# A change to a kernel

A Trainium2 kernel in raw Bass. Each change is traced through the code before it is run; then its result is given, and at the end why.

## The inputs

From the reference program:

~~~python
D_MODEL = 1024
BATCH = 1
SEQ = 512
DEPTH = 2
DEC_BATCH = 8
DEC_SEQ = 4
PAST_LEN = 2048
PAGE_SIZE = 128
N_AB = (DEPTH + 1) // 2
N_C = DEPTH // 2
CONV_W = D_MODEL // 2
CONV_K = 3
N_HEADS = 8
NOPE_DIM = 64
ROPE_DIM = 32
V_DIM = 64
KV_RANK = 256
Q_RANK = 384
ROPE_THETA = 10000.0
ATTN_SCALE = (NOPE_DIM + ROPE_DIM) ** -0.5
Q_BLOCK = 128
MIX_WIDTH_AB = CONV_W + N_HEADS * V_DIM
IN_AB = 3 * CONV_W + Q_RANK + KV_RANK + ROPE_DIM
CHUNK = 128
GMLP_WIDTH = D_MODEL
GMLP_GROUPS = 8
GMLP_GROUP_W = GMLP_WIDTH // GMLP_GROUPS
D_FF = 4 * D_MODEL
PLE_DIM = 256
EPS = 1e-6
kernel_name = 'hybrid_conv_mla_gmlp_decoder_step'
~~~

The reference program's inputs, by name, type and shape:

~~~text
x_prompt: float32 [1, 512, 1024]
x_sample: float32 [8, 4, 1024]
cache_ckv: float32 [1, 160, 128, 256]
cache_kpe: float32 [1, 160, 128, 32]
state_conv: float32 [1, 8, 2, 512]
page_table: int32 [8, 16]
p_prompt: float32 [2, 1, 512, 256]
p_sample: float32 [2, 8, 4, 256]
norm_mix: float32 [2, 1024]
w_in_ab: float32 [1, 1024, 2208]
conv_w: float32 [1, 3, 512]
q_norm: float32 [1, 384]
w_uq: float32 [1, 384, 768]
kv_norm: float32 [1, 256]
w_uk: float32 [1, 256, 8, 64]
w_uv: float32 [1, 256, 8, 64]
w_out_ab: float32 [1, 1024, 1024]
w_in_c: float32 [1, 1024, 2048]
v_norm: float32 [1, 1024]
w_s: float32 [1, 8, 128, 128]
b_s: float32 [1, 8, 128]
w_out_c: float32 [1, 1024, 1024]
norm_ffn: float32 [2, 1024]
w_ff1: float32 [2, 1024, 4096]
w_ff2: float32 [2, 4096, 1024]
norm_ple: float32 [2, 1024]
w_ple_gate: float32 [2, 1024, 1024]
w_ple: float32 [2, 256, 1024]
norm_f: float32 [1024]
~~~

## The kernel

This version passes the check below. Parts that the changes do not touch are left out, as marked.

~~~python
from contextlib import ExitStack
import numpy as np
import concourse.bass as bass
from concourse import mybir
P = 128
D = 1024
KD = D // P
TP, NB, TD = 512, 8, 4
TS = NB * TD
T = TP + TS
TH = T // 2
CW, H, NOPE, ROPE, VD, R, QR = 512, 8, 64, 32, 64, 256, 384
# ... lines 13 to 16 left out
UNIT = 2048
SLOTS = 4
U_INAB, N_INAB = 0, 9
U_OUTAB = U_INAB + N_INAB
U_FFN = [U_OUTAB + 4, 0]
# ... lines 22 to 28 left out
T_COL = [0, 1, 3, 4, 6, 7]
# ... lines 30 to 47 left out
T_G = {name: T_SP + i for i, name in enumerate(sum(SPATIAL.values(), []))}
# ... lines 49 to 51 left out
T_PLE = [{name: T_PP[l] + i for i, name in enumerate(PLE_TILES)} for l in range(2)]
PLE_AT = {(0, 2): "p1", (0, 3): "norm", (0, 4): "p2", (0, 5): "p3", (0, 6): "p4",
          (1, 0): "p5", (1, 1): "p6", (1, 2): "p7", (1, 3): "g2", (1, 5): "g3"}
H_OUTAB = 0
H_FFN = [8, 0]
H_GATE = [16, 0]
H_OUTC = 24
# ... lines 59 to 86 stand in the diff
STEP_AT = {n: (c, part) for c, steps in CONV_STEPS.items() for n, part in steps.items()}
def item(n):
    pair, r = divmod(n, 8)
    return 2 * pair + r % 2, r // 2
ORDER = P1, P3, P2, P6, P5, P7, P4 = range(7)
READ = [P2, P6, P3, P7, P5, P4]
# ... lines 93 to 95 left out
G_GATE = [G_FFN[0] + 32, 0]
# ... lines 97 to 103 left out
def unit_of(g):
    return g + U_OUTAB + sum(g >= first for first in (G_GATE[0], G_GATE[0] + 1, G_INC, G_GATE[1], G_GATE[1] + 1))
def group_of(u):
    if u >= U_OUTAB and u not in TILE_UNITS:
        return u - U_OUTAB - sum(u > t for t in TILE_UNITS)
def done(g, product):
    return 7 * g + product + 1
def slot_of(t):
    if t < T_OUTAB:
        return 2 if t == T_N0 else (0, 1, 3)[(t - (t > T_N0)) % 3]
    for l in range(2):
        if t == T_PLE[l]["g6"]:
            return (7 * (G_GATE[l] + 1) + P3) % BANKS // 2
# ... lines 117 to 122 left out
def ring_of(u):
    return RING_OF.get(u, u % SLOTS)
def build(nc, a):
# ... lines 126 to 130 left out
    with ctx:
        def sb(name, shape, dt=F):
            return ctx.enter_context(nc.sbuf_tensor(name, shape, dt))
        def sem(name):
            return ctx.enter_context(nc.semaphore(name))
        h = sb("h", [P, KD, T])
        A = sb("A", [P, KD, T])
        B = sb("B", [P, KD, T])
        XIN, HID = (A, B), (B, A)
        ring = sb("ring", [P, SLOTS, UNIT])
# ... lines 141 to 143 left out
        rstd = sb("rstd", [P, T])
        arena = sb("arena", [P, 27432])
        stage = arena[:, 0:9792].rearrange("p (c t) -> p c t", c=18)
        attw = arena[:, 9792:16192]
        S = arena[:, 16192:26432]
# ... lines 149 to 182 left out
        stg = arena[:, 15936:18112].rearrange("p (c t) -> p c t", c=4)
# ... lines 184 to 226 left out
        N1, N2 = slice(0, TH), slice(TH, T)
        quarter = lambda u, i, j: ring[:, u % SLOTS, :].rearrange("p (c j i m) -> p c j i m", c=4, j=2, i=2)[:, :, j, i, :]
        wsum = lambda g, n: S[:, 2048 * (1 - g % 2):2048 * (1 - g % 2) + 2048].rearrange("p (n c m) -> p n c m", n=4, c=4)[:, n - 1]
        work = lambda n: S[:, 4096 + TH * n:4096 + TH * n + TH]
        c22_of, c21_of = (lambda j: rbuf[:, j % 2, N1]), (lambda j: rbuf[:, j % 2, N2])
        p1_of, c11_of, c12_of = (lambda g: work(g % 2)), (lambda g: work(2 + g % 2)), (lambda g: work(4 + g % 2))
        quarters = lambda g, j: (c11_of(g), c12_of(g), c22_of(j), c21_of(j))
        u2, u3, u4, c2 = work(6), work(7), work(8), work(9)
        sum_at = lambda base, n: arena[:, base + TH * n:base + TH * n + TH]
        SUMS = (lambda n, c: sum_at(4 * TH * c, n)), (lambda n, c: sum_at(16 * TH + 4 * TH * c, n))
# ... lines 237 to 248 stand in the diff
        c_out = lambda g: {"P2": c_tile(g, 0, N1), "P3": c_tile(g, 0, N2), "P4": c_tile(g, 1, N1), "P5": c_tile(g, 1, N2)}
        XT_IN, XT_OUT = SUMS[1], SUMS[0]
        XT_GATE = SUMS
        bank = lambda g, n: psum[:, (7 * g + n) % BANKS, 0:TH]
        slot = lambda t: psum[:, 2 * slot_of(t):2 * slot_of(t) + 2, :]
        halves = lambda x: x.rearrange("p (a t) -> p a t", a=2)
        pv = lambda t: slot(t)[:, :, 0:TH]
# ... lines 256 to 278 left out
        psum_full = sem("psum_full")
        psum_free = sem("psum_free")
        x_ready = sem("x_ready")
# ... lines 282 to 288 left out
        act_x = sem("act_x")
        dve_x = sem("dve_x")
        conv_done = sem("conv_done")
        conv_x = sem("conv_x")
        conv_wsum = sem("conv_wsum")
        conv_prod = sem("conv_prod")
# ... lines 295 to 300 stand in the diff
        pnorm = sem("pnorm")
        pt_full = sem("pt_full")
        pt_ready = sem("pt_ready")
        y_full = sem("y_full")
        y_free = sem("y_free")
        ql_ready = sem("ql_ready")
# ... lines 307 to 314 left out
        v_used = sem("v_used")
# ... lines 316 to 360 left out
        def _(sp):
            def unit(u):
                if u >= U_OUTAB + 4:
                    if group_of(u - SLOTS) is not None:
                        sp.wait_ge(prod, done(group_of(u - SLOTS), P4))
                    else:
                        sp.wait_ge(psum_full, tiles_through(u - SLOTS))
                sp.dma_start(ring[:, ring_of(u), :], a["weights"][u]).then_inc(w_loaded[u % SLOTS], 16)
            xT = a["xT"].rearrange("(k p) t -> p k t", p=P)
            for i in range(4):
                sp.dma_start(h[:, 2 * i:2 * i + 2, :], xT[:, 2 * i:2 * i + 2, :]).then_inc(x_loaded[i], 16)
                if i == 0:
                    sp.dma_start(gains[:], a["gains"]).then_inc(gains_loaded, 16)
                    sp.dma_start(ring[:, 0, 0:UNIT // 2], a["weights"][0][:, 0:UNIT // 2]).then_inc(w_first, 16)
                elif i == 1:
                    sp.dma_start(ring[:, 0, UNIT // 2:], a["weights"][0][:, UNIT // 2:]).then_inc(w_loaded[0], 16)
# ... lines 377 to 386 left out
            sp.wait_ge(psum_full, T_COL[1] + 1)
            unit(4)
            sp.wait_ge(psum_full, T_COL[3] + 1)
            unit(3)
# ... lines 391 to 415 left out
            unit(5)
# ... lines 417 to 419 left out
            unit(6)
# ... lines 421 to 423 left out
            unit(7)
# ... lines 425 to 427 left out
            unit(8)
            keys(14)
            keys(15)
            sp.wait_ge(conv_prod, 35)
            unit(U_OUTAB)
            sp.wait_ge(sc_full, 24)
            x_again(0)
            x_again(1)
            sp.wait_ge(conv_prod, 42)
            unit(U_OUTAB + 1)
            sp.wait_ge(conv_added, len(C_ADDS))
            unit(U_OUTAB + 2)
            unit(U_OUTAB + 3)
            sp.wait_ge(conv_done, 1)
            sp.dma_start(a["convp"].rearrange("p c t -> p (c t)"), ctails[:, 0:8]).then_inc(stored, 16)
            sp.dma_start(a["convs"].rearrange("p c b t -> p (c b t)"), ctails[:, 8:72]).then_inc(stored, 16)
            sp.wait_ge(sc_full, NPR)
            x_again(2)
            x_again(3)
            for u in range(U_FFN[0], U_PLE[0]):
                unit(u)
            sp.dma_start(pemb[:], a["pemb"][0]).then_inc(pemb_loaded, 16)
            for u in range(U_PLE[0], U_FFN[1]):
                unit(u)
                if u == U_INC:
                    sp.wait_ge(psum_full, T_PLE[0]["norm"])
# ... lines 454 to 458 left out
            for u in range(U_FFN[1], U_PLE[1]):
                unit(u)
            sp.wait_ge(stored, 80)
            sp.dma_start(pemb[:], a["pemb"][1]).then_inc(pemb_loaded, 16)
            for u in range(U_PLE[1], N_UNITS):
                unit(u)
            def store(m, half):
                sp.dma_start(a["yT"][m * P:(m + 1) * P, half], A[:, m, half]).then_inc(stored, 16)
            for m in range(KD):
                sp.wait_ge(dve_half, m + 1)
                store(m, N1)
            for m in range(KD):
                sp.wait_ge(dve_x, 6 + m)
                store(m, N2)
            sp.wait_ge(stored, 80 + 32 * KD)
        @block.gpsimd
        def _(pool):
# ... lines 476 to 480 left out
            pool.tensor_tensor(vidx[:, 0, :], vidx[:, 0, :], vidx[:, 1, :], ALU.add).then_inc(vidx_step, 1)
            pool.wait_ge(vidx_step, 2)
            rows = a["rows"].rearrange("o (i t) r -> (o i) (t r)", t=2)
            def gather(s):
                for bb in range(4):
                    pool.indirect_dma_start(
                        v_buf(v_slot(s), bb), None, rows,
                        bass.IndirectOffsetOnAxis(ap=vidx[:, 0, 4 * s + bb:4 * s + bb + 1], axis=0))\
                        .then_inc(v_loaded[v_slot(s)], 16)
            steps = [0]
            def step(ins):
# ... lines 492 to 515 stand in the diff
                step(pool.tensor_tensor(s[1], X[:, 2 * c + 1, N2], s[0], ALU.subtract))
                step(pool.tensor_tensor(s[3], X[:, 2 * c + 1, N1], s[1], ALU.subtract))
                step(pool.tensor_tensor(s[2], X[:, 2 * c + 1, N2], X[:, 2 * c, N2], ALU.subtract))
                pool.nop().then_inc(xt_ready, 1)
            def gates(l):
                for c in range(3):
                    pool.wait_ge(x_ready, 8 * (2 + 3 * l) + 2 * c + 2)
                    token_sums(XIN[l], XT_GATE[l], c)
            gates(0)
            for g in range(6):
                if g == 4:
                    pool.wait_ge(dve_x, 5)
                    token_sums(A, XT_OUT, 0)
                    token_sums(A, XT_OUT, 1)
                pool.wait_ge(mixed_ready, g + 1)
                pool.wait_ge(act_x, 5 + 16 + 4 * (g // 2) + 2 * (g % 2) + 2)
                pool.tensor_tensor(A[:, g, :], A[:, g, :], sq[:, g % 2, :], ALU.mult).then_inc(mix_ready, 1)
                pool.wait_ge(mix_ready, g + 1)
            token_sums(A, XT_OUT, 2)
            gates(1)
        @block.tensor
        def _(pe):
# ... lines 538 to 540 left out
            def ones_tile(t, chunks):
                free(t)
                for n, c in enumerate(chunks):
                    for i in range(2):
                        last = pe.matmul(slot(t)[:, i, 0:TH], ones[:], c[:, TH * i:TH * i + TH],
                                         start=n == 0, stop=n == len(chunks) - 1)
                last.then_inc(psum_full, 1)
            def tile(t, lhs, x, ks, x_sem=None, x_base=0, q=None, q_tiles=0, q_x=0):
# ... lines 549 to 552 left out
                for k in range(ks):
                    if x_sem is not None:
                        pe.wait_ge(x_sem, x_base + k + 1 if q is None or not q_x else q * q_x + (x_base + k + 1))
                    for i in range(2):
                        w = lhs(k)
                        last = pe.matmul(slot(t)[0:w.shape[-1], i, 0:TH], w, x[:, k, TH * i:TH * i + TH],
                                         start=k == 0, stop=k == ks - 1)
                last.then_inc(psum_full, 1)
# ... lines 561 to 569 left out
            def bank_free(g, n):
                if 7 * g + n >= BANKS:
# ... lines 572 to 574 left out
                    else:
                        pe.wait_ge(dve_read, 6 * gb + READ.index(nb) + 1)
# ... lines 577 to 617 left out
            def ple(l):
# ... lines 619 to 622 left out
                def some(name, j=None):
# ... lines 624 to 629 left out
                    else:
# ... lines 631 to 634 left out
                        if name == "g6":
                            pe.wait_ge(dve_read, 6 * (G_GATE[l] + 1) + READ.index(P3) + 1)
                        if name == "g7":
                            free(T_PLE[l][name])
                            for i in range(2):
# ... lines 640 to 642 left out
                                end.then_inc(half_full if i == 0 else psum_full, 1)
# ... lines 644 to 660 left out
            def last_gates():
                t6, t7, v = T_PLE[1]["g6"], T_PLE[1]["g7"], U_PLE[1] + 4
                wg = ring[:, v % SLOTS, :].rearrange("p (k m) -> p k m", k=KD)
                def half_tile(t, i, ks):
                    for k in ks:
                        end = pe.matmul(slot(t)[:, i, 0:TH], wg[:, k, (t - t6) * P:(t - t6 + 1) * P],
                                        XIN[1][:, k, TH * i:TH * i + TH], start=k == 0, stop=k == KD - 1)
                    return end
                def sums(i, x, start, stop):
                    for b in range(3):
                        n = P if b < 2 else TH - 2 * P
                        end = pe.matmul(half_sums(i, b)[0:n], x[:, TH * i + P * b:TH * i + P * b + n],
                                        ones[:, 0:4], start=start, stop=stop)
                    return end
                def spread(i):
                    pe.wait_ge(diag_ready, i + 1)
                    pe.matmul(psum[:, B_SPREAD[i], 0:TH], ones[:], rstd[:, TH * i:TH * i + TH],
                              start=True, stop=True).then_inc(spread_full, 1)
                pe.wait_ge(w_loaded[v % SLOTS], 16 * (v // SLOTS + 1))
                pe.wait_ge(dve_read, 6 * (G_GATE[1] + 1) + READ.index(P3) + 1)
# ... lines 681 to 684 left out
                half_tile(t6, 1, range(KD)).then_inc(psum_full, 1)
# ... lines 686 to 691 left out
                half_tile(t7, 1, range(KD - 1, KD)).then_inc(psum_full, 1)
# ... lines 693 to 697 left out
            def in_ab(n):
                u = n // 2
                w = ring[:, ring_of(u), :].rearrange("p (k m) -> p k m", k=KD)
                def lhs(k):
                    if n == 0 and k == 0:
                        pe.wait_ge(w_first, 16)
                    elif n == 0 and k == 4 or n and n % 2 == 0 and k == 0:
                        pe.wait_ge(w_loaded[u % SLOTS], 16 * (u // SLOTS + 1))
                    return w[:, k, (n % 2) * P:(n % 2 + 1) * P]
                tile(T_COL[n], lhs, A, KD, x_ready, 0)
            def conv_product(g, p):
                u = 3 + g
                w, x = {"P1": (c_quarter(u, 0, 0), lambda c: A[:, 2 * c, N1]),
                        "P2": (c_quarter(u, 0, 1), lambda c: A[:, 2 * c + 1, N1]),
                        "P3": (c_sum(g, 3), lambda c: A[:, 2 * c + 1, N2]),
                        "P4": (c_quarter(u, 1, 1), lambda c: c_xs(3, c)),
                        "P5": (c_sum(g, 1), lambda c: c_xs(0, c)),
                        "P6": (c_sum(g, 2), lambda c: c_xs(1, c)),
                        "P7": (c_sum(g, 0), lambda c: c_xs(2, c))}[p]
                at = CONV_ORDER.index((g, p))
# ... lines 718 to 724 stand in the diff
                    pe.wait_ge(conv_copied, at - 1)
                for c in range(4):
                    last = pe.matmul(psum[:, 2 + at % 2, 0:TH], w[:, c, :], x(c), start=c == 0, stop=c == 3)
                last.then_inc(conv_prod, 1)
            in_ab(0)
            in_ab(1)
# ... lines 731 to 738 left out
            t, w = T_COL[5], ring[:, ring_of(2), :].rearrange("p (k m) -> p k m", k=KD)
            free(t)
            for k in range(KD):
                for i in range(2):
                    last = pe.matmul(slot(t)[64 * i:64 * i + 64, 0, 0:TH], w[:, k, P:P + 64], A[:, k, TH * i:TH * i + TH],
                                     start=k == 0, stop=k == KD - 1)
            last.then_inc(psum_full, 1)
# ... lines 746 to 764 left out
            def keys_up(m):
# ... lines 766 to 770 left out
                last.then_inc(psum_full, 1)
# ... lines 772 to 830 left out
            def values_pair(s):
# ... lines 832 to 843 left out
                last.then_inc(v_used, 1)
# ... lines 845 to 849 left out
            for i in range(4):
# ... lines 851 to 855 left out
                last.then_inc(psum_full, 1)
# ... lines 857 to 860 left out
            def paged(n):
                k, step = divmod(n, 4)
# ... lines 863 to 878 left out
            def out_first(product_n, cs):
                lhs, x, c_sem, x_at = {P1: (quarter(U_OUTAB, 0, 0), lambda c: B[:, 2 * c, N1], None, None),
# ... lines 881 to 886 left out
            for n in range(NPR + 2):
# ... lines 888 to 906 left out
                if n == 31:
                    pe.wait_ge(w_loaded[U_OUTAB % SLOTS], 16 * (U_OUTAB // SLOTS + 1))
# ... lines 909 to 952 left out
            def spatial(name):
# ... lines 954 to 979 left out
                last.then_inc(psum_full, 1)
# ... lines 981 to 998 left out
        def _(act):
            def norm_chunk(n, h_base, X, m):
                if h_base is not None:
                    act.wait_ge(h_done, h_base + m + 1)
                act.activation(X[:, m, :], h[:, m, :], ACT.Copy, scale=gain(n, m)).then_inc(x_ready, 1)
# ... lines 1004 to 1008 left out
            def norm_in(n, h_base, last_reader, X):
                if last_reader:
                    act.wait_ge(psum_full, last_reader)
# ... lines 1012 to 1016 left out
            def copy_p1(g):
                act.wait_ge(prod, done(g, P1))
                if g >= 2:
                    act.wait_ge(dve_read, 6 * (g - 2) + READ.index(P6) + 1)
                act.activation(p1_of(g), bank(g, P1), ACT.Copy).then_inc(p1_read, 1)
            def up_group(l, g, f, j):
# ... lines 1023 to 1025 left out
                act.activation(HID[l][:, 2 * j, N1], c11_of(f), ACT.Square).then_inc(hid11_ready, 1)
# ... lines 1027 to 1029 left out
                act.activation(HID[l][:, 2 * j, N2], c12_of(f), ACT.Square).then_inc(hid12_ready, 1)
# ... lines 1031 to 1041 left out
            def last_chunks(n, h_base, X):
                act.wait_ge(h_done, h_base + 8)
                for m in (6, 7):
                    act.activation(X[:, m, :], h[:, m, :], ACT.Copy, scale=gain(n, m)).then_inc(x_ready, 1)
# ... lines 1046 to 1054 left out
            def gates(l):
                def emb(m):
                    t = T_PLE[l][f"p{m}"]
                    act.wait_ge(psum_full, t + 1)
# ... lines 1059 to 1100 left out
            def last_gates(sigmoid, chunk):
                def squared(m, half):
                    act.activation(sq[:, m % 2, half], h[:, m, half], ACT.Square).then_inc(half_squared, 1)
                def scaled(m, half):
                    act.activation(A[:, m, half], h[:, m, half], ACT.Copy, scale=gain(6, m)).then_inc(half_scaled, 1)
# ... lines 1106 to 1123 left out
                act.activation(rbuf[:, 0, N1], psum[:, B_SPREAD[0], 0:TH], ACT.Copy).then_inc(spread_copied, 1)
# ... lines 1125 to 1133 left out
            for m in range(8):
                if m % 2 == 0:
                    act.wait_ge(x_loaded[m // 2], 16)
                act.activation(A[:, m, :], h[:, m, :], ACT.Copy, scale=gain(0, m)).then_inc(x_ready, 1)
# ... lines 1138 to 1142 left out
            def qkv_square(i):
                act.wait_ge(psum_free, max(T_COL[i] + 1, i + 2))
# ... lines 1145 to 1153 left out
            def rotary_copy(c):
                act.wait_ge(psum_full, T_ROT[c] + 1)
                act.activation(halves(rot_at[c]), pv(T_ROT[c]), ACT.Copy).then_inc(rot_copied, 1)
            def conv_copy(g, p):
                act.wait_ge(conv_prod, conv_done_at(g, p))
                if p in c_part:
                    if g:
                        act.wait_ge(conv_added, C_ADDS.index((g - 1, {"P1": "u2", "P6": "c12", "P7": "c2"}[p])) + 1)
                    out = c_part[p]
                else:
                    free = {2: (1, 1), 3: (2, 3), 4: (3, 4), 5: (5, 5)}.get(g)
                    if free:
                        act.wait_ge(conv_read, free[p in ("P4", "P5")])
                    out = c_out(g)[p]
                act.activation(out, psum[:, 2 + CONV_ORDER.index((g, p)) % 2, 0:TH], ACT.Copy).then_inc(conv_copied, 1)
            def keys_odd(c):
                act.wait_ge(psum_full, T_UK + c + 1)
# ... lines 1171 to 1227 left out
            def gelu(j, n):
# ... lines 1229 to 1231 left out
                act.activation(dst[:, 2 * (j % 4) + n // 2, (N1, N2, N2, N1)[n]], src, ACT.Gelu).then_inc(act_x, 1)
# ... lines 1233 to 1254 left out
        def _(dve):
            full = lambda t: dve.wait_ge(psum_full, t + 1)
            chain = sem("dve_chain")
# ... lines 1258 to 1262 left out
            def sum_sq(n, m):
                dve.wait_ge(sq_ready, 8 * n + m + 1)
                if m:
                    dve.wait_ge(sum_step, 8 * n + m)
                    dve.tensor_tensor(ssum[:], ssum[:], sq[:, m % 2, :], ALU.add).then_inc(sum_step, 1)
                else:
                    dve.tensor_copy(ssum[:], sq[:, 0, :]).then_inc(sum_step, 1)
            def norm_root(n, t, x, width):
                full(t)
                dve.tensor_scalar(halves(x), pv(t), 1.0 / width, EPS, ALU.mult, ALU.add).then_inc(var_ready, 1)
                dve.wait_ge(var_ready, n + 1)
                dve.nop().then_inc(psum_free, 1)
# ... lines 1275 to 1277 left out
            def weight_sums(g, part):
                u = unit_of(g)
                if part == 0:
                    dve.wait_ge(w_loaded[u % SLOTS], 16 * (u // SLOTS + 1))
                    if g >= 2:
                        dve.wait_ge(prod, done(g - 2, P4))
                    link(dve.tensor_tensor(wsum(g, 1), quarter(u, 1, 0), quarter(u, 1, 1), ALU.add))
                    link(dve.tensor_tensor(wsum(g, 2), wsum(g, 1), quarter(u, 0, 0), ALU.subtract))
                else:
                    dve.tensor_tensor(wsum(g, 3), quarter(u, 0, 0), quarter(u, 1, 0), ALU.subtract)
                    link(dve.tensor_tensor(wsum(g, 4), quarter(u, 0, 1), wsum(g, 2), ALU.subtract))
                    dve.nop().then_inc(wsum_ready, 1)
            def token_sums(X, XS, c, ready, t0=0, t1=TH):
# ... lines 1291 to 1296 left out
                if ready is not None:
                    dve.nop().then_inc(ready, 1)
            def add_up(out, g, n, more, freed=True):
                ins = dve.tensor_tensor(out, bank(g, n), more, ALU.add)
                if freed:
                    ins.then_inc(dve_read, 1)
                    dve.wait_ge(dve_read, 6 * g + READ.index(n) + 1)
                else:
                    link(ins)
            def combine(g, c11, c12, take11, take12, take22, take21, mid=None, c22=None, c21=None, hook=None):
# ... lines 1307 to 1313 left out
                dve.wait_ge(prod, done(g, P2))
# ... lines 1315 to 1317 left out
                dve.wait_ge(prod, done(g, P6))
# ... lines 1319 to 1322 left out
                dve.wait_ge(prod, done(g, P5))
# ... lines 1324 to 1327 left out
                dve.wait_ge(prod, done(g, P7))
# ... lines 1329 to 1334 left out
                dve.wait_ge(prod, done(g, P4))
# ... lines 1336 to 1338 left out
            def up_group(l, g, f, j, mid=None):
                X = HID[l]
                def square(half):
                    link(dve.scalar_tensor_tensor(X[:, 2 * j + 1, half], c2, 0.0, c2, ALU.max, ALU.mult))
                    dve.nop().then_inc(hid2_ready, 1)
                if f >= 2:
                    dve.wait_ge(hid12_ready, f - 1)
                combine(g, c11_of(f), c12_of(f), lambda: dve.nop().then_inc(c11_ready, 1),
                        lambda: dve.nop().then_inc(c12_ready, 1), lambda: square(N2), lambda: square(N1), mid)
# ... lines 1348 to 1350 left out
            def down_group(l, g, j):
                def add(m, half, x):
# ... lines 1353 to 1356 left out
            def project(g, h_base, n, l):
                def add(m, half, x):
                    link(dve.tensor_tensor(h[:, m, half], h[:, m, half], x, ALU.add))
                for j in range(4):
# ... lines 1361 to 1366 left out
                    dve.nop().then_inc(h_done, 2)
                    if j:
                        sum_sq(n, 2 * j - 2)
                        sum_sq(n, 2 * j - 1)
                        dve.wait_ge(x_ready, 8 * (1 + 3 * l) + 2 * j)
                        token_sums(XIN[l], XT[l], j - 1, xt_ready)
                dve.wait_ge(x_ready, 8 * (1 + 3 * l) + 8)
# ... lines 1374 to 1376 left out
            def scale(l):
                t = T_PP[l] - 1
                full(t)
                dve.tensor_scalar(halves(rstd[:]), pv(t), 1.0 / D, EPS, ALU.mult, ALU.add).then_inc(scale_ready, 1)
                dve.wait_ge(scale_ready, 2 * l + 1)
                dve.nop().then_inc(psum_free, 1)
                dve.reciprocal(rstd[:], rstd[:]).then_inc(scale_ready, 1)
                dve.wait_ge(scale_ready, 2 * l + 2)
            def ffn(l, n):
                for q in range(4):
# ... lines 1387 to 1389 left out
                    for j in range(4):
                        g = G_FFN[l] + 8 * q + 4 + j
                        down_group(l, g, j)
                        if q == 3:
                            dve.nop().then_inc(h_done, 2)
# ... lines 1395 to 1397 left out
                dve.wait_ge(x_ready, 8 * n + 8)
# ... lines 1399 to 1402 left out
            def ple(l, n_root, n):
                def scaled_quarter(j, i):
                    x = quarters(G_GATE[l] + j, j)[i]
                    link(dve.tensor_tensor(x, x, rstd[:, (N1, N2, N2, N1)[i]], ALU.mult))
                    dve.nop().then_inc(gate_in, 1)
# ... lines 1408 to 1412 left out
                def scaled_tile(m, x):
                    t = T_PLE[l][f"g{m}"]
                    full(t)
                    dve.tensor_tensor(halves(x), pv(t), halves(rstd[:]), ALU.mult).then_inc(gate_in, 1)
                    dve.wait_ge(gate_in, 13 * l + {2: 6, 3: 9, 6: 11, 7: 12}[m])
                    dve.nop().then_inc(psum_free, 1)
# ... lines 1419 to 1423 left out
                def add_h(m):
                    dve.wait_ge(h_done, H_GATE[l] + m - 7)
                    dve.tensor_tensor(h[:, m, :], h[:, m, :], pp[l][:, m, :], ALU.add).then_inc(h_done, 1)
# ... lines 1427 to 1462 left out
                for j, take, hook in ((0, first, None), (1, second, between)):
                    c11, c12, c22, c21 = quarters(G_GATE[l] + j, j)
                    combine(G_GATE[l] + j, c11, c12, lambda: take(0), lambda: take(1), lambda: take(2), lambda: take(3),
                            c22=c22, c21=c21, hook=hook)
                sum_sq(n, 3)
                if l == 0:
                    dve.wait_ge(x_ready, 8 * n + 2)
# ... lines 1470 to 1476 left out
                if l == 0:
                    dve.wait_ge(x_ready, 8 * n + 6)
# ... lines 1479 to 1483 left out
                for i, half in enumerate((N1, N2)):
# ... lines 1485 to 1488 left out
                    dve.tensor_tensor(x[:, half], slot(t)[:, i, 0:TH], rstd[:, half], ALU.mult).then_inc(gate_in, 1)
                    dve.wait_ge(gate_in, 13 * l + 12 + i)
                    if i:
                        dve.nop().then_inc(psum_free, 1)
                    dve.wait_ge(gate_out, 13 * l + 12 + i)
                    link(dve.tensor_tensor(pp[l][:, 7, half], pp[l][:, 7, half], x[:, half], ALU.mult))
                    link(dve.tensor_tensor(h[:, 7, half], h[:, 7, half], pp[l][:, 7, half], ALU.add))
                dve.nop().then_inc(h_done, 1)
                if l == 0:
                    dve.wait_ge(x_ready, 32)
# ... lines 1499 to 1503 left out
            norm_root(0, T_N0, rstd[:], D)
            def scaled(n, out):
                full(T_COL[n])
                dve.tensor_tensor(halves(out), pv(T_COL[n]), halves(rstd[:]), ALU.mult).then_inc(psum_free, 1)
            def conv_wsums(g, i):
                u = 3 + g
                w = lambda i, j: c_quarter(u, i, j)
                if i == 0:
                    dve.wait_ge(w_loaded[u % SLOTS], 16 * (u // SLOTS + 1))
# ... lines 1513 to 1519 stand in the diff
                            2: (c_sum(g, 1), w(0, 0), ALU.subtract), 3: (w(0, 1), c_sum(g, 2), ALU.subtract)}[i]
                dve.tensor_tensor(c_sum(g, i), a, b, op).then_inc(conv_wsum, 1)
                dve.wait_ge(conv_wsum, 4 * g + i + 1)
            def conv_add(g, x):
                p1, p6, p7 = c_part["P1"], c_part["P6"], c_part["P7"]
                out = c_out(g)
                last = {"c11": "P2", "u2": "P6", "u3": "P7", "u4": "P5", "c2": "P4", "c12": "P3"}[x]
                dve.wait_ge(conv_copied, conv_done_at(g, last))
                if x == "c2":
                    both = halves(stg[:, (2 * g + 1) % 4, :])
                    link(dve.tensor_tensor(both, both, p7.unsqueeze(1).broadcast_to([P, 2, TH]), ALU.add))
                else:
                    to, more = {"c11": (out["P2"], p1), "u2": (p6, p1), "u3": (p7, p6), "u4": (p6, out["P5"]),
                                "c12": (out["P3"], p6)}[x]
                    link(dve.tensor_tensor(to, to, more, ALU.add))
                dve.nop().then_inc(conv_added, 1)
            def conv(c, part):
                hc, gc, gb = (stg[:, (3 * c + i) % 4, :] for i in ((0, 2, 1) if c == 3 else (0, 1, 2)))
# ... lines 1538 to 1543 stand in the diff
                    link(dve.tensor_scalar(acc[:, 0:TP], up[:, b, 0:TP], tap(0, c), None, ALU.mult))
                    dve.nop().then_inc(conv_read, 1)
                elif part == 1:
                    link(dve.tensor_scalar(tok(acc[:, TP:T]), ups(c, 0, 4), tap(0, c), None, ALU.mult))
                    link(dve.scalar_tensor_tensor(acc[:, 0:TP], up[:, b, 1:1 + TP], tap(1, c), acc[:, 0:TP],
                                                  ALU.mult, ALU.add))
                    link(dve.scalar_tensor_tensor(tok(acc[:, TP:T]), ups(c, 1, 4), tap(1, c), tok(acc[:, TP:T]),
                                                  ALU.mult, ALU.add))
                elif part == 2:
                    link(dve.scalar_tensor_tensor(acc[:, 0:TP], up[:, b, 2:2 + TP], tap(2, c), acc[:, 0:TP],
                                                  ALU.mult, ALU.add))
# ... lines 1555 to 1560 stand in the diff
                    link(dve.tensor_copy(ctails[:, 8 + 16 * c:24 + 16 * c].rearrange("p (b t) -> p b t", b=NB), ups(c, 4, 2)))
                    if c == 3:
                        dve.nop().then_inc(conv_done, 1)
            def new_max():
                dve.wait_ge(new_full, 1)
                link(dve.tensor_tensor(Pn, psum[:, 5, 0:64].rearrange("p (g k) -> p g k", g=2), smask, ALU.add))
# ... lines 1567 to 1569 left out
                dve.nop().then_inc(n_max, 1)
            def block_max(k):
                g, r = divmod(k, 4)
# ... lines 1573 to 1575 left out
            def turned(k):
                dve.wait_ge(st_full, k + 1)
                if k:
                    dve.wait_ge(v_used, 2 * k)
# ... lines 1580 to 1583 left out
            def new_out():
                dve.wait_ge(on_full, 1)
                link(dve.tensor_copy(acc, psum[:, 5, :].rearrange("p (g r) -> p g r", g=2)))
                dve.nop().then_inc(o_read, 1)
            def block_out(k):
                g, r = divmod(k, 4)
                dve.wait_ge(v_used, 2 * k + 2)
                dve.wait_ge(s_exp, k + 1)
                dve.wait_ge(s_rescale, k + 1)
                link(dve.scalar_tensor_tensor(acc[:, g, :], acc[:, g, :], rescale(g, r), psum[:, 5, 0:R], ALU.mult, ALU.add))
                dve.nop().then_inc(o_read, 1)
                link(dve.scalar_tensor_tensor(run_sum(g, r + 1), run_sum(g, r), rescale(g, r), block_sum(g, r + 1),
                                              ALU.mult, ALU.add))
                if r == 3:
                    link(dve.reciprocal(run_inv(g), run_sum(g, 4)))
                    link(dve.tensor_scalar(acc[:, g, :], acc[:, g, :], run_inv(g), None, ALU.mult))
                    dve.nop().then_inc(oT_ready, 1)
# ... lines 1601 to 1604 left out
            def paged(n):
                k, step = divmod(n, 4)
# ... lines 1607 to 1609 left out
                elif n == 1:
                    new_turned()
                    turned(0)
                elif step == 0 and k < N_BLOCKS:
                    turned(k)
                if step == 0 and k:
                    block_out(k - 1)
                if step == 2 and k + 1 < N_BLOCKS:
# ... lines 1618 to 1620 left out
                elif n == 18:
                    out_turned(0)
                elif n in (25, 26):
                    dve.wait_ge(k_scored, 15)
                    weight_sums(G_OUTAB, n - 25)
                elif n == 27:
                    dve.wait_ge(k_scored, 16)
                    token_sums(B, XT_AB, 2, None, 0, TP - TH)
# ... lines 1629 to 1635 stand in the diff
                    out_turned(1)
                for g, x in C_ADD_AT.get(n, ()):
                    conv_add(g, x)
                for g, i in C_WSUM_AT.get(n, ()):
                    conv_wsums(g, i)
                if n in STEP_AT:
# ... lines 1642 to 1648 left out
            dve.nop().then_inc(dve_x, 3)
            scaled(4, ckv[:, 1, :])
            full(T_COL[5])
            for i, half in enumerate((N1, N2)):
                rows = slice(64 * i, 64 * i + 64)
                link(dve.tensor_tensor(kx[0:64, half], slot(T_COL[5])[rows, 0, 0:TH], rstd[rows, half], ALU.mult))
            dve.nop().then_inc(psum_free, 1)
# ... lines 1656 to 1658 left out
            dve.nop().then_inc(dve_x, 1)
            dve.wait_ge(c_loaded, 64)
            def heads(c):
                t = T_HEADS[c]
                full(t)
                link(dve.tensor_scalar(qs[:, c, :], slot(t)[:, 1, TH - TS:TH], SCALE, None, ALU.mult))
                dve.nop().then_inc(heads_scaled, 1)
                link(dve.tensor_scalar(halves(Q[0:64, 2 * c, :]), pv(t)[0:64], SCALE, None, ALU.mult))
                dve.wait_ge(q_odd, c + 1)
                dve.nop().then_inc(psum_free, 1)
            def rotary(c):
# ... lines 1670 to 1672 left out
                dve.nop().then_inc(psum_free, 1)
            def swapped(c):
# ... lines 1675 to 1677 left out
                dve.nop().then_inc(psum_free, 1)
                for j in range(4):
                    link(dve.tensor_tensor(Q[64:96, 4 * c + j, :], rbuf[32 * j:32 * j + 32, 0, :],
                                           rbuf[32 * j:32 * j + 32, 1, :], ALU.add))
            def keys_even(c):
# ... lines 1683 to 1685 left out
                dve.nop().then_inc(psum_free, 1)
# ... lines 1687 to 1694 left out
            dve.nop().then_inc(qs_ready, 1)
# ... lines 1696 to 1700 left out
            dve.nop().then_inc(kpe_ready, 1)
# ... lines 1702 to 1712 left out
            dve.nop().then_inc(ql_ready, 1)
# ... lines 1714 to 1721 left out
            dve.nop().then_inc(ql_ready, 1)
# ... lines 1723 to 1752 left out
            dve.wait_ge(v_used, 16)
# ... lines 1754 to 1757 left out
            def vsum(m):
                dve.wait_ge(vsq_ready, m + 1)
                if m:
                    dve.wait_ge(vsum_step, m)
                    dve.tensor_tensor(ssum[:], ssum[:], sq[:, m % 2, :], ALU.add).then_inc(vsum_step, 1)
# ... lines 1763 to 1769 left out
            def v_norm(t):
# ... lines 1771 to 1777 left out
                dve.nop().then_inc(psum_free, 1)
# ... lines 1779 to 1781 left out
            def gated(g):
# ... lines 1783 to 1785 left out
                dve.tensor_tensor(A[:, g, :], A[:, g, :], sq[:, g % 2, :], ALU.mult).then_inc(mix_ready, 1)
                dve.wait_ge(mix_ready, g + 1)
            def spatial(name):
# ... lines 1789 to 1794 left out
                elif kind == "t":
# ... lines 1796 to 1798 left out
                    if g == 7:
                        dve.nop().then_inc(dve_x, 1)
# ... lines 1801 to 1806 left out
                else:
# ... lines 1808 to 1814 left out
                    dve.scalar_tensor_tensor(mixed[:, TP:T], smix[:, g, :], gain(7, g), bias[:, g, P:P + 32],
                                             ALU.mult, ALU.add).then_inc(mixed_ready, 1)
            def inc_group(j):
                g = G_INC + j
                c11, c12, c22, c21 = c11_of(g), c12_of(g), c22_of(j), c21_of(j)
                def scaled_quarter(x, half):
                    link(dve.tensor_tensor(x, x, rstd[:, half], ALU.mult))
                    dve.nop().then_inc(quarter_ready, 1)
# ... lines 1823 to 1851 left out
            def gate_scaled(m, i):
# ... lines 1853 to 1857 left out
                dve.tensor_tensor(rbuf[:, m - 6, half], slot(t)[:, i, 0:TH], rstd[:, half], ALU.mult).then_inc(gate_in, 1)
            def gate_added(m, i):
# ... lines 1860 to 1864 left out
                dve.tensor_tensor(h[:, m, half], h[:, m, half], pp[1][:, m, half], ALU.add).then_inc(h_done, 1)
            def half_sum(m, half):
                dve.wait_ge(half_squared, {(6, 0): 1, (7, 0): 2, (6, 1): 3}[m, int(half is N2)])
                link(dve.tensor_tensor(ssum[:, half], ssum[:, half], sq[:, m % 2, half], ALU.add))
            def variance(i):
# ... lines 1870 to 1872 left out
                dve.tensor_scalar(vn[0:TH - 2 * P, 3 * i + 2:3 * i + 3], half_sums(i, 2)[0:TH - 2 * P, 0:1],
                                  1.0 / D, EPS, ALU.mult, ALU.add).then_inc(var_ready, 1)
# ... lines 1875 to 1883 left out
            def out_first(*ms):
                for m in ms:
                    if m == 0:
                        dve.wait_ge(spread_copied, 1)
                    if m < 6:
                        dve.wait_ge(x_ready, 48 + m + 1)
                    else:
                        dve.wait_ge(half_scaled, m - 5)
                    dve.tensor_tensor(A[:, m, N1], A[:, m, N1], rbuf[:, 0, N1], ALU.mult).then_inc(dve_half, 1)
# ... lines 1893 to 1903 left out
            dve.nop().then_inc(half_summed, 1)
# ... lines 1905 to 1909 left out
            dve.nop().then_inc(half_summed, 1)
# ... lines 1911 to 1920 left out
            for m in range(8):
                if m < 6:
                    dve.wait_ge(x_ready, 48 + m + 1)
                else:
                    dve.wait_ge(half_scaled, m - 3)
                dve.tensor_tensor(A[:, m, N2], A[:, m, N2], psum[:, B_SPREAD[1], 0:TH], ALU.mult).then_inc(dve_x, 1)
# ... lines 1927 to 2015 left out
~~~

## The check

Each version is built for the chip and then run in the instruction-level simulator with its race detector on. The run must end, and the outputs must be finite and agree with the reference within bounds. A version can fail by a data race, a semaphore race, a deadlock, NaN or inf, wrong values, a read of memory that it has not written, or a refusal by the build. The simulator fills memory that was never written with NaN and refuses most reads of bytes that still belong to an earlier tile.

## Change 1, to the kernel above

~~~diff
--- before.py
+++ after.py
@@ -59,28 +59,35 @@
 H_FFN[1] = 32
 H_GATE[1] = 40
 NPR = H * 4
-C_START = (1, 6, 11, 15, 19, 23)
+C_START = (0, 5, 10, 15, 19, 23)
 def conv_items(g):
     if g == 5:
         return (("P1",), ("P6",), ("P5", "P7"), ("P4",), ("P3",), ("P2",))
-    if g < 2:
+    if g == 0:
+        return (("P1", "P2"), ("P7",), ("P6", "P5"), ("P4",), ("P3",))
+    if g < 3:
         return (("P1",), ("P2", "P6"), ("P7",), ("P5", "P4"), ("P3",))
     return (("P1",), ("P2", "P6"), ("P5", "P7"), ("P3", "P4"))
 CONV_AT = {C_START[g] + i: [(g, p) for p in ps] for g in range(6) for i, ps in enumerate(conv_items(g))}
 CONV_ORDER = [x for n in sorted(CONV_AT) for x in CONV_AT[n]]
 C_WSUM = {"P7": 0, "P5": 1, "P6": 2, "P3": 3}
-C_WSUM_AT = {}
-for _g in range(6):
+C_WSUM_AT = {0: [(0, 0), (0, 1)], 1: [(0, 2)], 2: [(0, 3)]}
+for _g in range(1, 6):
     for _i in range(4):
-        C_WSUM_AT.setdefault(max(C_START[_g] - 2 + _i, _i // 2 if _g == 0 else 0), []).append((_g, _i))
+        C_WSUM_AT.setdefault(C_START[_g] - 2 + _i, []).append((_g, _i))
 C_ADDS = [(g, x) for g in range(6) for x in (("u2", "u3", "u4", "c2", "c12", "c11") if g == 5 else
                                              ("c11", "u2", "u3", "u4", "c2", "c12"))]
 C_ADD_AT = {}
 for _g, _x in C_ADDS:
-    _at = {"c11": (2, 2, 6), "u2": (2, 2, 2), "u3": (3, 3, 3), "u4": (4, 3, 3), "c2": (4, 4, 4), "c12": (5, 4, 5)}[_x]
-    C_ADD_AT.setdefault(C_START[_g] + _at[0 if _g < 2 else 1 if _g < 5 else 2], []).append((_g, _x))
+    _at = {"c11": (2, 2, 2, 6), "u2": (3, 2, 2, 2), "u3": (3, 3, 3, 3), "u4": (4, 4, 3, 3), "c2": (4, 4, 4, 4),
+           "c12": (5, 5, 4, 5)}[_x]
+    C_ADD_AT.setdefault(C_START[_g] + _at[0 if _g == 0 else 1 if _g < 3 else 2 if _g < 5 else 3], []).append((_g, _x))
+C_SCALED = [(g, i) for g in range(6) for i in (1, 0)]
+C_SCALED_AT = {}
+for _g, _i in C_SCALED:
+    C_SCALED_AT.setdefault(C_START[_g] + (((5, 4), (5, 4), (5, 4), (4, 4), (4, 4), (6, 4))[_g][_i]), []).append((_g, _i))
 CONV_STEPS = {0: {7: 0, 8: 1, 9: 2, 12: 3}, 1: {16: 0, 17: 1, 18: 2, 19: 3}, 2: {20: 0, 21: 1, 22: 2, 24: 3},
-              3: {27: 0, 28: 1, 29: 2, 30: 3}}
+              3: {28: 0, 29: 1, 30: 2, 31: 3}}
 def conv_done_at(g, p):
     return CONV_ORDER.index((g, p)) + 1
 N_BLOCKS = 8
@@ -237,12 +244,13 @@
         XT, HT = (SUMS[0], SUMS[1]), (SUMS[1], SUMS[0])
         XT_AB = lambda n, c: sum_at((12672, 11584, 23008, 16 * TH)[c], n)
         ring_flat = ring[:, 2:4, :].rearrange("p s n -> p (s n)")
-        c_xs = lambda n, c: A[:, 2 * c, N2] if n == 0 else ring_flat[:, TH * (3 * c + n - 1):TH * (3 * c + n)]
-        c_part = {x: ring_flat[:, TH * (12 + i):TH * (13 + i)] for i, x in enumerate(("P1", "P6", "P7"))}
+        c_room = lambda i: ring_flat[:, 2 * UNIT - TH * i - TH:2 * UNIT - TH * i]
+        c_xs = lambda n, c: A[:, 2 * c, N2] if n == 0 else c_room((4, 0, 8)[n - 1] + c)
+        c_part = {x: c_room(12 + i) for i, x in enumerate(("P1", "P6", "P7"))}
         c_quarter = lambda u, i, j: ring[:, ring_of(u), :].rearrange("p (c j i m) -> p c j i m", c=4, j=2, i=2)[:, :, j, i, :]
         sq_flat = sq[:, :, :].rearrange("p i t -> p (i t)")
         c_aux = ((sq_flat[:, 512:1024], ssum[:, 0:512], sq_flat[:, 0:512]),
-                 (arena[:, 8960:9472], rstd[:, 0:512], arena[:, 12544:13056]))
+                 (arena[:, 8960:9472], arena[:, 13056:13568], arena[:, 12544:13056]))
         c_sum = lambda g, i: (c_quarter(3 + g, 1, 0) if i == 1 else
                               c_aux[g % 2][(0, None, 1, 2)[i]].rearrange("p (c m) -> p c m", c=4))
         c_tile = lambda g, i, half: stg[:, (2 * g + i) % 4, half]
@@ -295,6 +303,7 @@
         conv_copied = sem("conv_copied")
         conv_added = sem("conv_added")
         conv_read = sem("conv_read")
+        conv_scaled = sem("conv_scaled")
         sc_full = sem("sc_full")
         pmax = sem("pmax")
         pexp = sem("pexp")
@@ -492,24 +501,31 @@
                 steps[0] += 1
                 ins.then_inc(pool_step, 1)
                 pool.wait_ge(pool_step, steps[0])
-            pool.wait_ge(psum_full, T_COL[5] + 1)
+            pool.wait_ge(x_ready, 8)
             pool.wait_ge(rstd_done, 1)
             for c in range(4):
-                for k in (2 * c, 2 * c + 1):
-                    step(pool.tensor_tensor(A[:, k, :], A[:, k, :], rstd[:], ALU.mult))
-                s = [c_xs(n, c) for n in range(4)]
-                step(pool.tensor_tensor(s[2], A[:, 2 * c + 1, N2], A[:, 2 * c, N2], ALU.subtract))
-                step(pool.tensor_tensor(s[0], A[:, 2 * c, N2], A[:, 2 * c, N1], ALU.subtract))
-                step(pool.tensor_tensor(s[1], A[:, 2 * c + 1, N2], s[0], ALU.subtract))
-                step(pool.tensor_tensor(s[3], A[:, 2 * c + 1, N1], s[1], ALU.subtract))
-                pool.nop().then_inc(conv_x, 1)
+                step(pool.tensor_tensor(c_xs(2, c), A[:, 2 * c + 1, N2], A[:, 2 * c, N2], ALU.subtract))
+                if c < 3:
+                    step(pool.tensor_tensor(c_xs(1, c), c_xs(2, c), A[:, 2 * c, N1], ALU.add))
+            pool.wait_ge(psum_full, T_COL[5] + 1)
+            step(pool.tensor_tensor(c_xs(1, 3), c_xs(2, 3), A[:, 6, N1], ALU.add))
+            for c in range(4):
+                step(pool.tensor_tensor(c_xs(3, c), A[:, 2 * c + 1, N1], c_xs(1, c), ALU.subtract))
+                step(pool.tensor_tensor(c_xs(0, c), A[:, 2 * c, N2], A[:, 2 * c, N1], ALU.subtract))
+            pool.nop().then_inc(conv_x, 1)
             pool.wait_ge(psum_full, T_UQ + 8)
             gather(1)
             pool.wait_ge(kpe_ready, 1)
             gather(0)
-            for s in range(2, 16):
-                pool.wait_ge(v_used, s - 1)
-                gather(s)
+            for n in range(32):
+                if n % 4 >= 2 and n < 30:
+                    s = 2 * (n // 4) + n % 4
+                    pool.wait_ge(v_used, s - 1)
+                    gather(s)
+                for g, i in C_SCALED_AT.get(n, ()):
+                    tile = stg[:, (2 * g + i) % 4, :]
+                    pool.wait_ge(conv_added, C_ADDS.index((g, "c2" if i else "c11" if g == 5 else "c12")) + 1)
+                    pool.tensor_tensor(tile, tile, rstd[:], ALU.mult).then_inc(conv_scaled, 1)
             def token_sums(X, XS, c):
                 s = [XS(n, c) for n in range(4)]
                 step(pool.tensor_tensor(s[0], X[:, 2 * c, N2], X[:, 2 * c, N1], ALU.subtract))
@@ -718,7 +734,7 @@
                 if p == "P1":
                     pe.wait_ge(w_loaded[u % SLOTS], 16 * (u // SLOTS + 1))
                 if at == 0:
-                    pe.wait_ge(conv_x, 4)
+                    pe.wait_ge(conv_x, 1)
                 if p in C_WSUM:
                     pe.wait_ge(conv_wsum, 4 * g + C_WSUM[p] + 1)
                 if at >= 2:
@@ -1513,7 +1529,7 @@
                     if g >= 2:
                         dve.wait_ge(conv_prod, 7 * (g - 1))
                     elif g == 1:
-                        dve.wait_ge(conv_x, 4)
+                        dve.wait_ge(conv_x, 1)
                 if g < 2 and i >= 2:
                     dve.wait_ge(stored, 32)
                 a, b, op = {0: (w(0, 0), w(1, 0), ALU.subtract), 1: (w(1, 0), w(1, 1), ALU.add),
@@ -1538,6 +1554,7 @@
                 b = c % 2
                 acc = B[:, c, :]
                 if part == 0:
+                    dve.wait_ge(conv_scaled, 1 + max(C_SCALED.index(divmod(i, 2)) for i in (3 * c, 3 * c + 1 + (c == 3))))
                     link(dve.tensor_tensor(up[:, b, 2:UPS], gc[:, 0:TP], hc[:, 0:TP], ALU.mult))
                     link(dve.tensor_copy(ups(c, 0, 2), stt[:, c, :, :]))
                     link(dve.tensor_tensor(ups(c, 2, 4), tok(gc[:, TP:T]), tok(hc[:, TP:T]), ALU.mult))
@@ -1555,6 +1572,7 @@
                     link(dve.scalar_tensor_tensor(tok(acc[:, TP:T]), ups(c, 2, 4), tap(2, c), tok(acc[:, TP:T]),
                                                   ALU.mult, ALU.add))
                 else:
+                    dve.wait_ge(conv_scaled, 1 + C_SCALED.index(divmod(3 * c + 2 - (c == 3), 2)))
                     link(dve.tensor_tensor(acc, acc, gb, ALU.mult))
                     dve.nop().then_inc(conv_read, 1)
                     link(dve.tensor_copy(ctails[:, 2 * c:2 * c + 2], up[:, b, TP:UPS]))
@@ -1629,7 +1647,7 @@
                 elif n == 29:
                     dve.wait_ge(conv_prod, conv_done_at(5, "P3"))
                     token_sums(B, XT_AB, 0, xt_ready)
-                elif n == 31:
+                elif n == 32:
                     dve.wait_ge(v_used, 15)
                     token_sums(B, XT_AB, 1, xt_ready)
                 elif n == 33:
~~~

### Trace

1. The hunks in order.
 - Schedule tables: `C_START`, `conv_items`, `C_WSUM_AT`, `C_ADD_AT`, the new `C_SCALED`/`C_SCALED_AT`, and conv 3 at 28..31.
 - Layout: `c_room` counts down from the top of ring slots 2 and 3. `c_xs` and `c_part` move into it. `c_aux[1][1]` moves from `rstd` to arena 13056:13568.
 - New semaphore `conv_scaled`.
 - Pool: operand sums are formed from unscaled A, `conv_x` is incremented once, the gathers sit in a loop over n, and stg tiles are multiplied by `rstd`.
 - PE and DVE: the `conv_x` wait goes from 4 to 1.
 - DVE `conv`: waits on `conv_scaled` in part 0 and the last part.
 - DVE `token_sums(B, XT_AB, 1)` moves from n 31 to 32.

2. Algebra. The old s1 was A1N2 - (A0N2 - A0N1). The new `c_xs(1,c)` is `c_xs(2,c) + A[:, 2c, N1]` = A1N2 - A0N2 + A0N1, which is the same. `c_xs(3)` = A1N1 - s1 and `c_xs(0)` = A0N2 - A0N1 are also unchanged. Scaling by `rstd` acts on token columns, so it may follow the matmul, provided all sums into a tile are finished. For tile i=1 the last add is c2. For i=0 it is c12 when g < 5 and c11 when g = 5, and the Pool wait picks exactly these. `c_xs(0)` overwrites A only after `psum_full` T_COL[5]+1, so `in_ab` has finished with it. Values close.

3. Product and weight-sum order. For g=0, sums 0 and 1 come at n=0, sum 2 at n=1 and sum 3 at n=2. The products are P1,P2 at 0, P7 at 1, P6,P5 at 2, P4 at 3 and P3 at 4, each no earlier than its sum. For g=1, sums come at 3..6; P6 at 6 needs sum 2 from 5, and P3 at 9 needs sum 3 from 6. For g=5, sums come at 21..24 and P6 at 24 needs sum 2 from 23. No cycle here.

4. Adds. g=0: c11 at 2, u2 and u3 at 3, u4 and c2 at 4, c12 at 5; P4 is at item 3 and P3 at item 4. g=1: 7, 7, 8, 9, 9, 10. g=5: u2 at 25, u3 at 26, u4 at 26, c2 at 27, c12 at 28, c11 at 29. This is the order of `C_ADDS`, so counts on `conv_added` name the intended adds. ACT's copy of P6 for g=2 (item 11) waits for c12 of g=1 (n=10), which closes.

5. `conv_scaled`. Pool order is (0,1) at 4, (0,0) at 5, (1,1) at 9, (1,0) at 10, (2,1) at 14, (2,0) at 15, g=3 at 19, g=4 at 23, (5,1) at 27 and (5,0) at 29. That equals `C_SCALED`. DVE waits in part 0 are 2, 6, 8, 11 at n = 7, 16, 20, 28. In the last part they are 4, 5, 10, 12 at n = 12, 19, 24, 31. Each is later than the scaling it needs. Conv 3 needs raw tiles 9, 11 and then 10, matching its (0, 2, 1) order. Does Pool stall behind a gather? At n=27 it is s=15 with `v_used` 14, supplied by earlier blocks. No cycle shows.

6. Tile reuse. ACT for g=3 waits `conv_read` 2 for P2/P3 and 3 for P4/P5. Conv 0's last part is at 12 and conv 1's part 0 at 16, while P5 of g=3 is at item 17. Since DVE increments `conv_read` after its `conv_scaled` wait, Pool has finished with a tile before ACT rewrites it.

7. `rstd` must now survive until n=29. The removed scratch use of `rstd` by odd groups goes with that, and DVE's wait for `conv_scaled` 12 precedes its later norm code. Arena 13056:13568 overlaps `XT_AB(·,0)`, which spans 12672..13760. Those sums wait for `conv_done_at(5, "P3")`, after P6 of g=5. Earlier owners of these columns are in omitted lines, so they are not judged.

8. Ring layout. `ring_flat` has 4096 columns; slot 2 is 0..2047 and slot 3 is 2048..4095.
 - `c_xs(2,c)` is rooms 0..3, columns 3008..4096, all slot 3.
 - `c_xs(1,c)` is rooms 4..7. Rooms 4..6 reach down to 2192, in slot 3. Room 7 is 1920..2192 and crosses into slot 2.
 - `c_xs(3,c)` is rooms 8..11, columns 832..1920, slot 2.
 - `c_part` P1, P6, P7 are rooms 12, 13, 14: 560..832, 288..560 and 16..288, all slot 2.

 Early writing: unit 2 is read from slot 2 until T_COL[5]. The first seven sums stay at or above column 2192, and room 7 is written after `psum_full` T_COL[5]+1. Closed, as far as the printed users of slot 3 go.

9. Late reuse. Who overwrites slots 2 and 3? The SP queue is not in the diff:
 `sp.wait_ge(conv_prod, 42)` then `unit(U_OUTAB + 1)`; `sp.wait_ge(conv_added, len(C_ADDS))` then `unit(U_OUTAB + 2)`.
 U_OUTAB = 9, so these are units 10 and 11. `quarter` reads them at `u % SLOTS`, slots 2 and 3, so the load of unit 10 must land in slot 2 even with `RING_OF` omitted.
 In the old layout `c_part` began at 12*272 = 3264, in slot 3, which the `conv_added` wait covered. Slot 2 held only matmul operands, for which `conv_prod` 42 was enough. Now `c_part` is in slot 2 and only `conv_prod` 42 stands before the DMA.

10. Does anything use `c_part` after `conv_prod` reaches 42? P2 of g=5 is the 42nd product. `conv_add(5, "c11")` first does `dve.wait_ge(conv_copied, conv_done_at(g, last))` with last = "P2", that is 42. Then it reads `p1`, ring slot 2 columns 560..832. ACT's copy of P2 itself waits for `conv_prod` 42, so this read always comes after the increment that releases SP. The DMA writes the whole 2048 columns of slot 2. The SP waits before it (`sc_full` 24, `conv_prod` 35) say nothing of DVE's adds, and the `conv_added` wait stands after `unit(U_OUTAB + 1)`. The Trainium skill's DMA page says the semaphore wait on the issuing sequencer happens before dispatch, so `conv_prod` 42 is the printed gate. Reads of `p6` in c12 (n=28) are exposed the same way.

11. Could the omitted `x_again` or gathers order it? `x_again(0)` and `x_again(1)` precede the wait, and their bodies are omitted. Waiting there for the last add would make the printed `conv_added` wait redundant, and nothing printed suggests it. On the printed lines there is no path from the DVE read of `p1` to the DMA write.

12. The move of `token_sums` to n=32 follows conv 3 at 31. It closes.

13. Forecast: schedule and algebra hold, but moving `c_part` into ring slot 2 leaves the load of unit 10 unordered with the last DVE adds. The race detector should report a DMA write against a DVE read of the same SBUF bytes, before any comparison of values.

Verdict before the run: it fails with a data race (chance of passing: 4 in 100).

### Result

The version failed with a data race.

~~~text
RaceCondition: Single-core race (core 0)
WRITE(ring) without proper synchronization with prior op READ(ring) which is DVE instruction #341, but this WRITE is only synchronized with DVE instructions through #336. The current op is SDMA packets on HWDGE queue of SP (qSPDynamicHW) engines 0,1,2,3,4,5,6,7,8,9,10,11,12,13,14,15 (#156 on engine 0).
Prior Instruction I-9541 : DVE TensorTensor wait:S[conv_copied]>=40 out=[dt.float32@arena_set+17568:[[27432, 128], [1, 544]]] in=[dt.float32@arena_set+17568:[[27432, 128], [1, 544]], dt.float32@ring_set+4112:[[8192, 128], [0, 2], [1, 272]]] op=AluOpType.add  update:S[dve_chain]++1
Current Instruction I-1018 :  SP DMACopy wait:S[conv_prod]>=42 out=[dt.float32@ring_set+4096:[[8192, 128], [1, 2048]]] in=[dt.float32@in_weights_set+2621440:[[2048, 128], [1, 2048]]] queue=qSPDynamicHW mode=Copy oob_is_err=True cce_op=AluOpType.bypass single_packet=False ant_dge_precooked=True  update:S[w_loaded2]+=16
~~~

## Trying a fix

Steps 9 and 10 found this. The read is a third exposed add, `conv_add(5, "c2")`: `conv_copied` 40 is P4, and ring column 4112 is room 14, P7. Unit 10 needs the `conv_added` wait before its load; slot 3 has no three rooms left for `c_part`.

~~~diff
--- before.py
+++ after.py
@@ -444,6 +444,6 @@
             x_again(1)
             sp.wait_ge(conv_prod, 42)
+            sp.wait_ge(conv_added, len(C_ADDS))
             unit(U_OUTAB + 1)
-            sp.wait_ge(conv_added, len(C_ADDS))
             unit(U_OUTAB + 2)
             unit(U_OUTAB + 3)
~~~

All 36 adds now precede the load, so every DVE read of `c_part` is covered; the last add waits for `conv_copied` 42, which covers ACT's writes too. The last add stands at n=29, before any printed need for unit 10, so a deadlock is unlikely. The remaining risk is a second fault hidden by this race, such as the earlier owners of arena 13056:13568 or the move of `token_sums` to n=32. Chance of passing: 84 in 100.

The patched version passed the check.

The pass confirms the cause: with `conv_added` ahead of `unit(U_OUTAB + 1)`, the race is gone and no second fault shows; the patched version was not run on a chip. This cures the fault without surplus order for slot 2, since the last add itself reads `p1` there. It gives up the overlap of unit 10's load with the last adds. The arena and `token_sums` risks did not materialise in this check.

## Why change 1 failed

The deciding rule comes from the message and the code: an overwrite needs a path from the last reader, and a count of products gives none from an add that no wait of PE before the last counted product covers, directly or through another engine. Before the change `c_part` stood at 3264..4080, in slot 3, whose load waited for all the adds. The Trainium skill's overview page calls unsynchronised access by independent engines a real hazard. On a chip the weights could replace p7, p6 or p1 before the adds and give wrong sums; not run.

The trace in hindsight. Steps 9 and 10 decided it. Step 10 named the reads in c11 and c12; the message reports the one in c2, an earlier add.

False, step 10: the SP waits "say nothing of DVE's adds". `conv_prod` 35 implies `conv_copied` 33, and the P6 copy of g=4 waits for c12 of g=3, so 24 adds are ordered; the last ones are not.

Step 11 inferred that the omitted `x_again` bodies give no order, and the message settles that. Steps 7 and 8 left other users of the arena and of slot 3 to omitted lines. The patched version keeps that layout and passes the check.

To carry over. When scratch moves between slots of a ring that a DMA refills, recheck each refill's wait against the last reader of every part now in that slot. A count of matmul products need not cover the last vector adds that read copied parts.
